# A change to a kernel

A Trainium2 kernel in Tile. Each change is traced through the code before it is run; then its result is given, and at the end why.

## The inputs

From the reference program:

~~~python
D_MODEL = 1024
BATCH = 1
SEQ = 1024
DEPTH = 1
DEC_BATCH = 1
DEC_SEQ = 256
PAST_LEN = 128
D_PLE = 256
D_CONV = D_MODEL // 2
D_RWKV = D_MODEL // 2
HEAD_SIZE = 64
N_HEADS = D_RWKV // HEAD_SIZE
LORA_W = 64
LORA_A = 64
LORA_G = 128
D_FF = 11 * D_MODEL // 4
NORM_EPS = 1e-6
GN_EPS = HEAD_SIZE * 1e-5
IN_SIZES = (D_CONV, D_CONV, D_CONV, D_RWKV, D_RWKV, D_RWKV,
            LORA_W + LORA_A, LORA_W + LORA_A, LORA_G, D_MODEL, D_MODEL)
IN_COLS = sum(IN_SIZES)
kernel_name = 'hybrid_bidir_conv_rwkv7_encoder'
_drawn_inputs = setup_inputs
def setup_inputs(seed: int = 0) -> dict:
    key = jax.random.key(seed)
    ks = iter(jax.random.split(key, 48))
    L = DEPTH
    def nrm(shape, scale):
        return scale * jax.random.normal(next(ks), shape, jnp.float32)
    def gain(shape):
        return 1.0 + nrm(shape, 0.05)
    return {
        'x_prompt': nrm((BATCH, SEQ, D_MODEL), 1.0),
        'x_sample': nrm((DEC_BATCH, DEC_SEQ, D_MODEL), 1.0),
        'p_prompt': nrm((DEPTH, BATCH, SEQ, D_PLE), 1.0),
        'p_sample': nrm((DEPTH, DEC_BATCH, DEC_SEQ, D_PLE), 1.0),
        'norm_mix_pre': gain((L, D_MODEL)),
        'norm_mix_post': gain((L, D_MODEL)),
        'norm_ffn_pre': gain((L, D_MODEL)),
        'norm_ffn_post': gain((L, D_MODEL)),
        'norm_ple_post': gain((L, D_MODEL)),
        'w_in': nrm((L, D_MODEL, IN_COLS), D_MODEL ** -0.5),
        'conv_w': nrm((L, 3, D_CONV), 3 ** -0.5),
        'conv_b': nrm((L, D_CONV), 0.02),
        'w_branch_a': nrm((L, D_CONV, D_MODEL), D_CONV ** -0.5),
        'shift_mu': jax.random.uniform(next(ks), (L, 2, LORA_W + LORA_A), jnp.float32, 0.2, 0.8),
        'decay_w0': -3.0 + nrm((L, 2, D_RWKV), 1.5),
        'decay_w2': nrm((L, 2, LORA_W, D_RWKV), 0.1),
        'iclr_a0': nrm((L, 2, D_RWKV), 0.5),
        'iclr_a2': nrm((L, 2, LORA_A, D_RWKV), LORA_A ** -0.5),
        'gate_g2': nrm((L, LORA_G, D_RWKV), LORA_G ** -0.5),
        'k_k': 0.85 + nrm((L, D_RWKV), 0.05),
        'k_a': 1.0 + nrm((L, D_RWKV), 0.05),
        'r_k': nrm((L, N_HEADS, HEAD_SIZE), 0.1),
        'gn_w': gain((L, D_RWKV)),
        'gn_b': nrm((L, D_RWKV), 0.02),
        'w_branch_b': nrm((L, D_RWKV, D_MODEL), D_RWKV ** -0.5),
        'w_out': nrm((L, D_MODEL, D_MODEL), D_MODEL ** -0.5),
        'w_up': nrm((L, D_MODEL, 2 * D_FF), D_MODEL ** -0.5),
        'ffn_conv_w': nrm((L, 3, 2 * D_FF), 3 ** -0.5),
        'ffn_conv_b': nrm((L, 2 * D_FF), 0.02),
        'w_down': nrm((L, D_FF, D_MODEL), D_FF ** -0.5),
        'w_ple': nrm((L, D_PLE, D_MODEL), D_PLE ** -0.5),
        'w_ple_gate': nrm((L, D_MODEL, D_MODEL), D_MODEL ** -0.5),
    }
def setup_inputs(seed=0):
    import zlib
    import numpy as np
    out = dict(_drawn_inputs(seed))
    spreads = {}
    factors = {'conv_b': 4.466,
     'decay_w2': 3.699,
     'k_k': 3.633,
     'k_a': 3.395,
     'gn_w': 3.322,
     'gn_b': 8.0,
     'ffn_conv_b': 3.845}
    for name, (base, spread) in spreads.items():
        noise = np.random.default_rng([zlib.crc32(name.encode()), seed]).standard_normal(out[name].shape)
        drawn = base * np.exp(spread * noise) if base else spread * noise
        out[name] = __import__('jax').numpy.asarray(drawn.astype(out[name].dtype))
    for name, factor in factors.items():
        out[name] = (out[name] * factor).astype(out[name].dtype)
    return out
~~~

## The kernel

This version passes the check below. Parts that the changes do not touch are left out, as marked.

~~~python
import numpy as np
import concourse.bass as bass
import concourse.tile as tile
from concourse import mybir
F32 = mybir.dt.float32
F32R = mybir.dt.float32r
AF = mybir.ActivationFunctionType
ALU = mybir.AluOpType
PSUM = bass.MemoryType.PSUM
DRAM = bass.MemoryType.DRAM
D = 1024
T = 1280
NT = 10
NCH = 20
DC = 512
# ... lines 16 to 20 left out
OFF = dict(hc=0, b=512, c=1024, r=1536, k=2048, v=2560, zf=3072, zb=3200, gd=3328,
           gc=3456, gr=4480)
C_ID = 0
C_MQ = (128, 192)
C_MS = (256, 320)
C_IND = 384
C_EARLY = C_IND + 32
C_SCAN = C_EARLY
C_BO = C_SCAN + 1300
C_WI = C_BO + 128
C_N = C_WI + 256
def constants():
# ... lines 33 to 37 left out
    c[:, C_MQ[0]:C_MQ[0] + 64] = s <= t
    c[:, C_MS[0]:C_MS[0] + 64] = s < t
    c[:, C_MQ[1]:C_MQ[1] + 64] = s >= t
    c[:, C_MS[1]:C_MS[1] + 64] = s > t
    c[:, C_SCAN:C_SCAN + 1300] = (np.arange(1300) % 65 != 0)[None, :]
    wi = np.zeros((128, 8, 32))
    for r in range(4):
# ... lines 45 to 51 stand in the diff
class B:
    def __init__(self, tc, I, O):
        self.tc, self.nc, self.I, self.O = tc, tc.nc, I, O
    def sb(self, pool, shape, dt=F32, tag=None, bufs=None):
        kw = {} if bufs is None else dict(bufs=bufs)
        return pool.tile(shape, dt, name=tag, tag=tag, **kw)
    def split(self, x, hi, lo, lo_eng=None, hi_eng=None):
        nc = self.nc
        (hi_eng or nc.scalar).copy(hi, x)
        (lo_eng or nc.vector).tensor_tensor(lo, x, hi.bitcast(F32), ALU.subtract)
    def weight(self, pool, src, tag, bufs, lo_eng=None, raws=2, dma=None):
        nc = self.nc
        K, M = src.shape
        kt = K // 128
        raw = self.sb(pool, [128, kt, M], F32, "raw", raws)
        lo = self.sb(pool, [128, kt, M], F32R, tag + "l", bufs)
        hi = self.sb(pool, [128, kt, M], F32R, tag + "h", bufs)
        (dma or nc.sync).dma_start(raw, src.rearrange("(k p) m -> p k m", p=128))
        self.split(raw, hi, lo, lo_eng)
        return hi, lo
    def mm3(self, out, nk, st, mv, start=True, stop=True):
        nc = self.nc
        for k in range(nk):
            sh, sl = st(k)
# ... lines 76 to 84 left out
    def newton(self, pool, ms, s, n, tag, V, R=None):
# ... lines 86 to 101 left out
def build(tc, I, O, dbg=None, upto=99):
    b = B(tc, I, O)
    nc = tc.nc
    sb = b.sb
    V, A, G, PE, SP = nc.vector, nc.scalar, nc.gpsimd, nc.tensor, nc.sync
    def tok(name, i, n=1):
        if i < 8:
# ... lines 109 to 122 stand in the diff
    open_pools = {}
    def pool(name, bufs=1, space=None, side=None, waits=None):
        kw = {}
        if waits is not None:
            kw["reuse_waits"] = waits
        if space is not None:
            kw["space"] = space
        if side is not None:
            kw["side"] = side
        cm = tc.tile_pool(name=name, bufs=bufs, **kw)
        p = cm.__enter__()
        open_pools[id(p)] = cm
        return p
    def close(*ps):
        for p in ps:
# ... lines 138 to 145 stand in the diff
    d_yc = dram([DC, T], "d_yc")
    d_th = [dram([D, T], "d_thc"), dram([D, T], "d_thr")]
    d_x1 = dram([T, D], "d_x1")
    d_u2 = dram([D, 512], "d_u2")
    d_t1 = dram([512, T // 2], "d_t1")
    d_c = dram([2 * (N0 + 2), 128, 512], "d_c")
    d_act = dram([FF, T], "d_act")
    cp = pool("cp")
    cst = sb(cp, [128, C_EARLY], F32, "cst")
    ident = cst[:, C_ID:C_ID + 128]
    ind = cst[:, C_IND:C_IND + 32]
    bon = sb(cp, [128, NT, 8], F32, "bon")
    up = pool("up", side="left")
    U = sb(up, [128, 8, 2, T], F32R, "U")
    class Pin:
        def __init__(self, e):
            self.e = e
        def __getattr__(self, nm):
            f = getattr(self.e, nm)
            return lambda *a, **k: tc.keep_in_program_order(f(*a, **k))
    free = PE, V, A, G, SP
    PE, V, A, G, SP = (Pin(e) for e in free)
    pmm = pool("pmm", 2, PSUM)
    pt = pool("pt", 3, PSUM)
    psm = pool("psm", 1, PSUM)
    wp = pool("wp", 1, side="right")
    wq = pool("wq", 1, side="right")
    pend = sb(wq, [128, 2, 4, NCH], F32, "pend")
    p1 = pool("p1", 1, side="right")
    PADS = (1, 513, 1027)
    SEQP = ((1, 1024), (1027, 256))
    ucm = lambda t0, n: (lambda k: (U[:, k, 0, t0:t0 + n], U[:, k, 1, t0:t0 + n]))
    def w_in(off, m=128):
        return I["w_in"][0, :, off:off + m]
    def mm3(out, st_, mv, k, last):
        (sh, sl), (mh, ml) = st_, mv
        PE.matmul(out, sh, mh, start=k == 0, stop=False)
        PE.matmul(out, sh, ml, start=False, stop=False)
        PE.matmul(out, sl, mh, start=False, stop=k == last)
    sides = []
    soon = []
    def side(fs):
        sides.extend(fs)
    def run_side(n=1000, qs=(soon, sides)):
        for q in qs:
            while q and n > 0:
                q.pop(0)()
                n -= 1
    class Block:
        parts, us, ahead, every = 1, 13.0, 4, 4
# ... lines 196 to 201 left out
        def split(self, _):
            self.w = sb(wp, [128, 8, 128], F32R, "wh", 2), sb(wp, [128, 8, 128], F32R, "wl", 2)
            A.copy(self.w[0], self.raw)
            yield
            self.low.tensor_tensor(self.w[1], self.raw, self.w[0].bitcast(F32), ALU.subtract)
        def units(self):
# ... lines 208 to 210 left out
            for (t0, n), po in zip(TTS, PADS):
                ps = sb(pmm, [128, 512], F32, "mm")[:, 0:n]
                for k in range(8):
                    mm3(ps, (hi[:, k, :], lo[:, k, :]), ucm(t0, n)(k), k, 7)
                    yield n / 512 * 0.65
                self.evac(ps, t0, n, po)
            if self.done:
                self.done()
    class Pair:
        parts, us, ahead, every = 2, 26.0, 36, 2
# ... lines 221 to 226 left out
        def units(self):
            for x in self.blocks:
                x.begin()
            for p, q in ((0, 0), (1, 0), (0, 1), (0, 2), (1, 1), (1, 2)):
                x, (t0, n), po = self.blocks[p], TTS[q], PADS[q]
                ps = sb(pmm, [128, 512], F32, "mm")[:, 0:n]
                for k in range(8):
                    mm3(ps, (x.w[0][:, k, :], x.w[1][:, k, :]), ucm(t0, n)(k), k, 7)
                    yield n / 512 * 0.65
                x.evac(ps, t0, n, po)
                if q == 2:
                    x.done()
    class VBlock:
        parts, us, ahead, every = 4, 52.0, 112, 8
        def __init__(self):
            self.raw, self.w = [], []
        def load(self, p):
            par, kb = p // 2, p % 2
            src = I["w_in"][0, :, OFF["v"]:OFF["v"] + DC].rearrange("(k p) (h q v) -> q k p h v", p=128, q=2, v=64)[par]
            raw = sb(wp, [128, 4, 256], F32, "raw", 2)
            for k in range(4):
                SP.dma_start(raw[:, k, :].rearrange("p (h v) -> p h v", v=64), src[kb * 4 + k])
            self.raw.append(raw)
        def split(self, p):
# ... lines 251 to 256 left out
            A.copy(hi, self.raw[p])
            yield
            V.tensor_tensor(lo, self.raw[p], hi.bitcast(F32), ALU.subtract)
            self.w.append((hi, lo))
        def units(self):
            for par, i2 in [(0, 0), (1, 0)] + [(par, i2) for par in range(2) for i2 in range(1, 5)]:
                ps = sb(pmm, [128, 2, 256], F32, "mm")
                for j in range(2):
                    tk = slice((2 * i2 + j) * 128, (2 * i2 + j + 1) * 128)
                    for k in range(8):
                        hi, lo = self.w[2 * par + k // 4]
                        mm3(ps[:, j, :], (U[:, k, 0, tk], U[:, k, 1, tk]), (hi[:, k % 4, :], lo[:, k % 4, :]), k, 7)
                        if (par, i2, j) == (0, 0, 0) and k in (1, 3):
                            fill.prepare()
# ... lines 271 to 277 stand in the diff
            self.left = left
            self.q = [(x, p) for x in items for p in range(x.parts)]
            self.nl = self.ns = self.planned = 0
            self.early = {}
            self.since = 0.0
        def load_next(self):
            if self.nl < len(self.q):
# ... lines 285 to 316 left out
        def run(self, us):
            self.debt += us
            while self.debt > 0:
                self.step()
        def step(self):
            t = self.unit()
            if t is not None:
                self.debt -= t
                self.since += t
                if self.since > self.pace:
                    run_side(1)
# ... lines 328 to 332 left out
    zs, ks, kks, kns, rs_, S1 = {}, {}, {}, {}, {}, {}
    def z_block(d):
        def begin():
            S1["z", d] = sb(p1, [128, 1284], F32, "t5", 3)
            for c in (0, 1025, 1026, 1283):
                G.memset(S1["z", d][:, c:c + 1], 0.0)
        def ev(ps, t0, n, po):
            A.copy(S1["z", d][:, po:po + n], ps)
        def done():
            z = S1["z", d]
            zw, za = sb(p1, [128, T], F32R, f"zw{d}"), sb(p1, [128, T], F32R, f"za{d}")
            z32 = sb(p1, [128, T], F32, "o5", 4)
# ... lines 345 to 349 left out
            lo, hi = slice(0, 64), slice(64, 128)
            fs += [lambda: A.activation(z32[lo], z32[lo], AF.Tanh),
                   lambda: A.copy(zw[lo], z32[lo]),
                   lambda: V.tensor_tensor(zw[hi], z32[lo], zw[lo].bitcast(F32), ALU.subtract),
                   lambda: A.copy(za[hi], z32[hi]),
                   lambda: V.tensor_tensor(za[lo], z32[hi], za[hi].bitcast(F32), ALU.subtract)]
            side(fs)
            zs[d] = zw, za
        x = Block(OFF["zf" if d == 0 else "zb"], ev, begin, done)
        x.low = G
        return x
    def gd_block():
        def begin():
            S1["g32"] = sb(p1, [128, T], F32, "t5", 3)
        def ev(ps, t0, n, po):
            A.activation(S1["g32"][:, t0:t0 + n], ps, AF.Tanh, scale=0.5)
        def done():
            g = S1["g32"]
            gh, gl = sb(p1b, [128, T], F32R, "k", 2), sb(p1b, [128, T], F32R, "gl")
            S1["g"] = gh, gl
            side([lambda: V.tensor_scalar(g, g, 0.5, 0.5, ALU.mult, ALU.add),
                  lambda: A.copy(gh, g),
                  lambda: V.tensor_tensor(gl, g, gh.bitcast(F32), ALU.subtract)])
        return Block(OFF["gd"], ev, begin, done)
    def g_out(i):
        gh, gl = S1["g"]
        tk = slice(i * 128, (i + 1) * 128)
        ps = sb(pt, [128, DC], F32, "tp")
        mm3(ps, (gh[:, tk], gl[:, tk]), S1["g2"], 0, 0)
# ... lines 379 to 389 stand in the diff
        def ev(ps, t0, n, po):
            A.copy(ks[hp][:, t0:t0 + n], ps)
        def done():
            def square():
                kk = kks[hp] = sb(p1b, [128, T], F32, "kk", 2)
# ... lines 395 to 417 stand in the diff
        def ev(ps, t0, n, po):
            A.copy(rs_[hp][:, t0:t0 + n], ps)
        return Block(OFF["r"] + hp * 128, ev, begin)
    def rk_prep(hp):
        def product():
            S1["rkk"] = sb(p1, [128, T], F32, "t5", 3)
            V.scalar_tensor_tensor(S1["rkk"], rs_[hp], pc("r_k", hp), ks[hp], ALU.mult, ALU.mult)
# ... lines 425 to 431 stand in the diff
            for r in range(2):
                SP.dma_start(raw[64 * r:64 * r + 64, w, :], I[nm][0, d])
    def lora_split(d):
        raw, hi, lo = S1["lw", d], sb(p1b, [128, 2, DC], F32R, f"lw{d}h"), sb(p1b, [128, DC], F32R, f"lw{d}l")
        lw.append((hi, lo))
        side([lambda: A.copy(hi, raw)] + [lambda w=w, x=slice(64 * w, 64 * w + 64): V.tensor_tensor(lo[x], raw[x, w], hi[x, w].bitcast(F32), ALU.subtract)
                                          for w in range(2)])
    def lora(d, hp, which):
        hs, rows = slice(hp * 128, (hp + 1) * 128), slice(64 * which, 64 * which + 64)
        run_side()
        ps = sb(psm, [128, 3 * 512], F32, "sm")
        z = zs[d][which]
        for t0, n in TTS:
            PE.matmul(ps[:, t0:t0 + n], lw[d][0][:, which, hs], z[:, t0:t0 + n], start=True, stop=False)
        for t0, n in TTS:
            PE.matmul(ps[:, t0:t0 + n], lw[d][1][rows, hs], z[rows, t0:t0 + n], start=False, stop=True)
        if which == 0:
            L = S1["L"] = sb(p1, [128, NCH, 65], F32, "o5", 4)
            lo = 1 if d == 0 else 0
            z0 = 0 if d == 0 else 64
            G.memset(L[:, :, z0:z0 + 1], 0.0)
            A.activation(L[:, :, lo:lo + 64], ps[:, 0:T].rearrange("p (c t) -> p c t", t=64), AF.Tanh,
                         bias=half[:, 4 * d + hp:4 * d + hp + 1], scale=0.5)
            Lf = L.rearrange("p c t -> p (c t)")
            Lv = Lf if d == 0 else Lf[:, ::-1]
            side([lambda: A.activation(L[:, :, lo:lo + 64], L[:, :, lo:lo + 64], AF.Identity, bias=1.0),
                  lambda: V.tensor_tensor_scan(Lv, cs1[:, 0:1300], Lv, 0.0, ALU.mult, ALU.add)])
        else:
            a = sb(p1, [128, T], F32, "o5", 4)
            A.activation(a, ps[:, 0:T], AF.Tanh, bias=half[:, 8 + 4 * d + hp:8 + 4 * d + hp + 1], scale=0.5)
            side(scaled_inputs(d, hp, S1["L"], a))
    def scaled_inputs(d, hp, L, a):
        S = {}
        inc, prv, end = (slice(1, 65), slice(0, 64), 64) if d == 0 else (slice(0, 64), slice(1, 65), 0)
        ch = lambda t: t.rearrange("p (c t) -> p c t", t=64)
        kk, r, k, kn = kks[hp], rs_[hp], ks[hp], kns[hp]
        def affine():
            S["kd"] = sb(p1, [128, T], F32, "o5", 4)
            A.activation(S["kd"], a, AF.Identity, scale=half[:, 16 + hp:17 + hp], bias=half[:, 20 + hp:21 + hp])
        def inverse():
            S["Pi"] = sb(wq, [128, T], F32, "cvy") if hp < 3 else sb(p1, [128, T], F32, "t5", 3)
            A.activation(ch(S["Pi"]), L[:, :, inc], AF.Exp, scale=EXPC / 2)
        def decay():
            S["P"] = sb(p1, [128, NCH, 65], F32, "o5", 4)
            A.activation(S["P"], L, AF.Exp, scale=-EXPC / 2)
# ... lines 477 to 482 left out
        def q_out():
            q = L.rearrange("p c t -> p (c t)")[:, 0:T]
            V.tensor_tensor(ch(q), ch(r), S["P"][:, :, inc], ALU.mult)
            to_in(d, "q", hp, q)
        def c_out():
            V.tensor_tensor(ch(S["Pi"]), ch(kk), S["P"][:, :, prv], ALU.mult)
            to_in(d, "c", hp, S["Pi"])
            A.copy(pend[:, d, hp, :], S["P"][:, :, end])
        return [affine, lambda: V.scalar_tensor_tensor(a, a, 1.0, kn, ALU.add, ALU.mult),
                lambda: V.tensor_tensor(S["kd"], S["kd"], k, ALU.mult), inverse, decay, k_out, b_out, q_out, c_out]
    cv = {}
    def conv(i):
        def begin_hc():
            cv["p"] = sb(wq, [128, 1284], F32, "cvp")
            for c in (0, 1025, 1026, 1283):
                G.memset(cv["p"][:, c:c + 1], 0.0)
        def begin_b():
            p = cv["p"]
            y = cv["y"] = sb(wq, [128, 1284], F32, "cvy")
            soon.extend([lambda: V.tensor_scalar(y[:, 1:1283], p[:, 1:1283], pc("conv_w", 4 + i), pc("conv_b", i), ALU.mult, ALU.add),
                  lambda: V.scalar_tensor_tensor(y[:, 1:1283], p[:, 0:1282], pc("conv_w", i), y[:, 1:1283], ALU.mult, ALU.add),
                  lambda: V.scalar_tensor_tensor(y[:, 1:1283], p[:, 2:1284], pc("conv_w", 8 + i), y[:, 1:1283], ALU.mult, ALU.add)])
        def ev_hc(ps, t0, n, po):
            A.copy(cv["p"][:, po:po + n], ps)
        def ev_c(ps, t0, n, po):
            V.tensor_tensor(cv["p"][:, po:po + n], ps, cv["p"][:, po:po + n], ALU.mult)
        def ev_b(ps, t0, n, po):
            run_side(3, (soon,))
            V.tensor_tensor(cv["y"][:, po:po + n], ps, cv["y"][:, po:po + n], ALU.mult)
            SP.dma_start(d_yc[i * 128:(i + 1) * 128, t0:t0 + n], cv["y"][:, po:po + n])
        return [Block(OFF["hc"] + i * 128, ev_hc, begin_hc), Block(OFF["c"] + i * 128, ev_c),
                Block(OFF["b"] + i * 128, ev_b, begin_b)]
    def gate(which, j):
# ... lines 516 to 522 stand in the diff
        items += [k_block(hp), r_block(hp)]
    items += [gate(0, 0), gate(1, 0)]
    items[-1].ahead, items[-1].every = 11, 2
    v_block = len(items)
    items.append(VBlock())
    for i in range(4):
        items += conv(i)
    for j in range(1, 8):
        items += [gate(0, j), gate(1, j)]
    left = sum(x.us for x in items)
# ... lines 533 to 536 left out
    class Branch:
        parts, us, ahead, every = 1, 6.4, 2, 3
        def __init__(self, which, j):
            self.which, self.j = which, j
        def load(self, _):
            self.raw = sb(wp, [128, 4, 128], F32, "raw", 2)
            SP.dma_start(self.raw, I[("w_branch_a", "w_branch_b")[self.which]][0, :, self.j * 128:(self.j + 1) * 128].rearrange("(k p) m -> p k m", p=128))
        def split(self, _):
            self.w = sb(wp, [128, 4, 128], F32R, "wh", 2), sb(wp, [128, 4, 128], F32R, "wl", 2)
            A.copy(self.w[0], self.raw)
            yield
            V.tensor_tensor(self.w[1], self.raw, self.w[0].bitcast(F32), ALU.subtract)
        def gate(self):
            if self.which == 0:
                self.th = sb(ab, [128, T], F32, "aj", 3)
            else:
                self.th = sb(wq, [128, T], F32, ("cvy", "cvp")[self.j % 2])
            SP.dma_start(self.th, d_th[self.which][self.j * 128:(self.j + 1) * 128, :])
        def units(self):
            (hi, lo), th, j = self.w, self.th, self.j
            for q, (t0, n) in enumerate(TTS):
                xh, xl = br[self.which][q]
# ... lines 559 to 562 left out
                t = th[:, t0:t0 + n]
                V.scalar_tensor_tensor(t, t, 1.0, ps, ALU.add, ALU.mult)
                if self.which == 1:
                    a, mh, ml = br["a", j].th[:, t0:t0 + n], MG[q][:, j, 0, :], MG[q][:, j, 1, :]
                    side([lambda t=t, a=a: V.tensor_tensor(t, t, a, ALU.add),
                          lambda t=t, mh=mh: A.copy(mh, t),
                          lambda t=t, mh=mh, ml=ml: V.tensor_tensor(ml, t, mh.bitcast(F32), ALU.subtract)])
            if self.which == 0:
                br["a", j] = self
            else:
                run_side()
# ... lines 574 to 577 left out
    class Out:
        ahead, every = 4, 4
        def __init__(self, h, tiles, parts):
            self.h, self.tiles, self.parts, self.raw, self.us = h, tiles, parts, [], 0
        def load(self, p):
            raw = sb(wp, [128, 2, 512], F32, "raw", 2)
            SP.dma_start(raw, I["w_out"][0, p * 256:p * 256 + 256, self.h * 512:self.h * 512 + 512].rearrange("(k p) m -> p k m", p=128))
            self.raw.append(raw)
        def split(self, p):
# ... lines 587 to 590 left out
            A.copy(hi, self.raw[p])
# ... lines 592 to 602 left out
    def half_out(i, h):
        q = min(i // 4, 2)
        tk = slice(i * 128 - TTS[q][0], (i + 1) * 128 - TTS[q][0])
        hs = slice(h * 512, (h + 1) * 512)
        ps = sb(pm4, [128, 512], F32, "m", 6)
# ... lines 608 to 618 left out
        A.activation(ps, ps, AF.Square, accum_out=br["ss", i][:, h:h + 1])
# ... lines 620 to 625 left out
        xs, S = xss[i], {}
# ... lines 627 to 682 left out
    AT = {0: ("a", 0), 1: ("a", 1), 5: ("a", 2), 3: ("a", 3), 4: ("b", 0), 2: ("b", 1), 6: ("b", 2)}
    def sums(dst, i, n, t1, t2):
# ... lines 685 to 695 left out
        def mix():
            V.tensor_tensor(b11, b12, b11, ALU.subtract)
            V.tensor_tensor(b12, b22, b12, ALU.subtract)
            V.tensor_tensor(b22, b22, b11, ALU.subtract)
            V.tensor_tensor(b21, b21, b22, ALU.subtract)
# ... lines 701 to 706 left out
        for which in range(2):
# ... lines 708 to 718 left out
    go = fill.run
# ... lines 720 to 723 left out
    PC, at = {}, 0
# ... lines 725 to 735 left out
    def root(i):
        if i < NT:
            s = S1["s", i] = sb(p0, [128, 1], F32, "s", 3)
            A.activation(s, S1["ms", i], AF.Sqrt)
            S1["rs", i] = b.newton(p0, S1["ms", i], s, 1, f"n0{i % 3}", V if i == 0 else G, V)
    def scale(i):
        if i < NT:
            S1["xs", i] = sb(p0, [128, D], F32, "xs", 2)
            V.scalar_tensor_tensor(S1["xs", i], X0[i], S1["rs", i], gmix, ALU.mult, ALU.mult)
    load_x0(0)
    SP.dma_start(cst[:, 0:128], I["consts"][:, 0:128])
    SP.dma_start(gmix, I["norm_mix_pre"].broadcast_to((128, D)))
# ... lines 748 to 751 left out
    junk = sb(p1, [128, D], F32, "o5", 4)
    warm = sb(p0, [128, 1], F32, "warm")
    G.memset(warm, 1.0)
# ... lines 755 to 766 left out
    for i in range(NT):
# ... lines 768 to 770 left out
        if i == 2:
            SP.dma_start(cst[:, 128:], I["consts"][:, 128:C_EARLY])
            for name, n in (("conv_w", 12), ("conv_b", 4), ("shift_mu", 2), ("decay_w0", 8),
                            ("iclr_a0", 8), ("k_k", 4), ("k_a", 4), ("r_k", 4)):
                ap = I[name]
# ... lines 776 to 782 left out
        for j in range(2):
            ps = sb(pt, [128, 4, 128], F32, "tp")
            for k in range(4):
                PE.transpose(ps[:, k, :], S1["xs", i][:, (4 * j + k) * 128:(4 * j + k + 1) * 128], ident)
            uh = U[:, 4 * j:4 * j + 4, 0, i * 128:(i + 1) * 128]
            A.copy(uh, ps)
            pss.append((ps, uh))
        for j, (ps, uh) in enumerate(pss):
# ... lines 791 to 796 left out
        if i == 6:
            ps = sb(pt, [128, 4, 128], F32, "tp")
            PE.transpose(ps[:, 0, 0:at], prow[0:at, :], ident[0:at, 0:at])
# ... lines 800 to 803 left out
        if i == 6:
            raw = sb(p0, [128, DC], F32, "sm", 1)
            for par in range(2):
                SP.dma_start(raw[:, par * 256:(par + 1) * 256].rearrange("p (h v) -> p h v", v=64),
                             I["gate_g2"][0].rearrange("k (h p v) -> p k h v", p=2, v=64)[par])
        if i == 9:
            S1["g2"] = sb(p1, [128, DC], F32R, "g2h"), sb(p1, [128, DC], F32R, "g2l")
            A.copy(S1["g2"][0], raw)
            V.tensor_tensor(S1["g2"][1], raw, S1["g2"][0].bitcast(F32), ALU.subtract)
        go((0, 0, 0, 2.6, 2.6, 2.6, 2.5, 2.6, 2.6, 2.6)[i])
    close(p0)
    p1b = pool("p1b", 1, side="right")
    cs1 = sb(p1b, [128, 1300], F32, "cs1")
    SP.dma_start(cs1, I["consts"][:, C_SCAN:C_BO])
    def mix(n, jobs):
        for us, j in jobs:
            go(us)
            j()
        fill.until(n + 1)
    fill.until(2)
    lora_load(0)
    lora_load(1)
    fill.pace = 0.6
    js = [(0.7, lambda i=i: g_out(i)) for i in range(NT)]
# ... lines 828 to 843 stand in the diff
    run_side()
    close(p1b, p1, psm, pt)
    pg = pool("pg", 4, PSUM, waits="tile")
    pa = pool("pa", 1, PSUM, waits="tile")
    wg = pool("wg", 1, side="right", waits="tile")
    wk = pool("wk", 1, side="right", waits="tile")
    sb(wk, [128, 8, 128], F32, "K", 1)
    LS = [sb(wk, [128, 3, 8, 64], F32, f"LS{i}") for i in range(4)]
    ZL = {}
    MT = [sb(wk, [128, 8, 64], F32, f"MT{i}") for i in range(2)]
    steps = [(0, g) for g in range(10)] + [(1, g) for g in (7, 6, 5, 4, 3, 2, 1, 0, 9, 8)]
    N = len(steps)
    st = {}
    vv = lambda t, g, par: t[par, g * 128:(g + 1) * 128, :].rearrange("(c t) m -> t c m", c=2)
    u4 = lambda t: t.rearrange("p (h c) t -> p h c t", c=2)
    halves = [slice(0, 64), slice(64, 128)]
    def load_k(n):
# ... lines 861 to 876 stand in the diff
    def load_v(n):
        if n >= N:
            return
        d, g = steps[n]
        SV = st[n]["SV"] = sb(wk, [128, 2, 2, 4, 64], F32, "SV", 2)
        if n in (0, 8, 10, 18):
            for par in range(2):
                V.memset(SV[halves[par], chunks(n)[0], par], 0.0)
        for par in range(2):
            SP.dma_start(SV[halves[1 - par], :, par].rearrange("t c h v -> t c (h v)"), vv(d_v, g, par))
    def a_gram(n, h):
        d, g = steps[n]
        S = st[n]
# ... lines 890 to 894 left out
        K, L, Zl, AT = S["K"], LS[n % 4], ZL[n % 3], S["AT"]
        bc = lambda c: cst[:, c:c + 64].unsqueeze(1).broadcast_to((128, 4, 64))
        MS, MQ = bc(C_MS[d]), bc(C_MQ[d])
        pss = [sb(pg, [128, 4, 128], F32, "g") for par in range(2)]
        us = slice(4 * h, 4 * h + 4)
        for u in range(4):
            for par in range(2):
                rw = halves[par]
                PE.matmul(pss[par][:, u, :], K[rw, 4 * h + u, :], L[rw, par::2 - par, 4 * h + u, :], start=True, stop=True)
        cc, qc = slice(0, 64), slice(64, 128)
        for par in range(2):
            rw, ow, co, qo, ps = halves[par], halves[1 - par], par * 64, (1 - par) * 64, pss[par]
            V.tensor_tensor(AT[rw, us], ps[rw, :, cc], MS[rw], ALU.mult)
            V.tensor_tensor(L[ow, par, us], ps[ow, :, cc], MS[ow], ALU.mult)
            V.tensor_tensor(Zl[:, par, us, qo:qo + 64], ps[:, :, qc], MQ, ALU.mult)
# ... lines 910 to 913 left out
    def a_t(n):
        K, Zl = st[n]["K"], ZL[n % 3]
        pss = [sb(pg, [128, 8, 64], F32, "g") for par in range(2)]
        for u in range(8):
            for par in range(2):
                PE.transpose(pss[par][:, u, :], K[halves[par], u, :], ident[halves[par], halves[par]])
        for par in range(2):
            A.copy(Zl[:, par, :, par * 64:par * 64 + 64], pss[par])
    def load_u(n):
        Ut = st[n]["U"] = sb(wk, [128, 32, 32], F32, "U", 2)
        for r in range(4):
            SP.dma_start(Ut[r * 32:(r + 1) * 32], st[n]["dA"])
        st[n]["W"] = sb(wk, [128, 8, 32], F32, "W", 2)
        SP.dma_start(st[n]["W"], I["consts"][:, C_WI:C_N].rearrange("p (c j) -> p c j", c=8))
    def b_inv(n):
        d, g = steps[n]
        S = st[n]
        Ut = S["U"]
        W = S["W"]
        for i in (range(31) if d == 0 else range(31, 0, -1)):
            cs = slice(0, i // 4 + 1) if d == 0 else slice(i // 4, 8)
            js = slice(i + 1, 32) if d == 0 else slice(0, i)
            nc_, nj = cs.stop - cs.start, js.stop - js.start
            tm = sb(wk, [128, 8, 32], F32, "tm", 1)
            G.tensor_tensor(tm[:, cs, js], W[:, cs, i:i + 1].broadcast_to((128, nc_, nj)),
                            Ut[:, i:i + 1, js].broadcast_to((128, nc_, nj)), ALU.mult)
            G.tensor_tensor(W[:, cs, js], W[:, cs, js], tm[:, cs, js], ALU.add)
    def quads(d):
        b1, b2 = (0, 1) if d == 0 else (1, 0)
        c1, c2 = slice(b1 * 32, b1 * 32 + 32), slice(b2 * 32, b2 * 32 + 32)
        r1 = [slice(par * 64 + b1 * 32, par * 64 + b1 * 32 + 32) for par in range(2)]
        r2 = [slice(par * 64 + b2 * 32, par * 64 + b2 * 32 + 32) for par in range(2)]
        return c1, c2, r1, r2
    def b_out(n):
        W = st[n]["W"]
        dW = st[n]["dW"] = dr.tile([32, 32, 32], F32, name="dW", tag="dW", bufs=2)
        for r in range(4):
            SP.dma_start(dW.rearrange("u (c r) j -> r u c j", r=4)[r], W[r * 32:(r + 1) * 32])
    def b_back(n):
        d, g = steps[n]
        Mt, dW = MT[n % 2], st[n]["dW"]
# ... lines 955 to 958 left out
        for par in range(2):
# ... lines 960 to 966 left out
        for par in range(2):
            V.transpose(Dm[r1[par]], MT[n % 2][r1[par], :, c1])
    def b_x2(n):
        d, g = steps[n]
        S = st[n]
        c1, c2, r1, r2 = quads(d)
        ps = sb(pg, [128, 4, 128], F32, "g")[:, 0:2, :].rearrange("p a (b j) -> p (a b) j", j=32)
# ... lines 974 to 977 left out
        for par in range(2):
# ... lines 979 to 981 left out
        S, Mt = st[n], MT[n % 2]
        c1, c2, r1, r2 = quads(d)
        ps = sb(pg, [128, 4, 128], F32, "g")[:, 0:2, :].rearrange("p a (b j) -> p (a b) j", j=32)
# ... lines 985 to 987 left out
        for par in range(2):
# ... lines 989 to 991 left out
    def c_p1(n, ci):
        S, c = st[n], chunks(n)[ci]
        SV, L = S["SV"], LS[n % 4]
        ps1 = sb(pa, [128, 4, 64], F32, "p1")
        for hp in range(4):
# ... lines 997 to 1002 left out
        S, c = st[n], chunks(n)[ci]
        Sc = S["Sc"] = sb(wk, [128, 4, 64], F32, "Sc", 1)
        for par in range(2):
            A.copy(Sc[halves[par]], S["SV"][halves[par], c, par])
    def c_sa(n, ci):
        S, c = st[n], chunks(n)[ci]
        SV, Mt, L = S["SV"], MT[n % 2], LS[n % 4]
        ps2 = sb(pa, [128, 4, 64], F32, "p1")
        psy = S["psy"] = sb(pa, [128, 4, 64], F32, "y")
        for hp in range(4):
# ... lines 1013 to 1018 left out
        for par in range(2):
# ... lines 1020 to 1022 left out
        S, order = st[n], chunks(n)
# ... lines 1024 to 1027 left out
            ps3 = sb(pa, [128, 4, 64], F32, "p1")
# ... lines 1029 to 1037 left out
        for hp in range(4):
# ... lines 1039 to 1048 left out
    for t, nm in ((gnw, "gn_w"), (gnb, "gn_b")):
        for par in range(2):
# ... lines 1051 to 1056 left out
        for t, src in zip(t4, (d_y[0], d_y[1], d_v, d_g)):
# ... lines 1058 to 1122 left out
    def gap(us, g=0):
# ... lines 1124 to 1178 left out
    pt = pool("pt3", 2, PSUM)
    ab = pool("ab", 1, side="right")
    pair = lambda nm, n: (sb(ab, [128, 4, n], F32R, nm + "h"), sb(ab, [128, 4, n], F32R, nm + "l"))
    br[0] = [pair(f"yc{q}", n) for q, (t0, n) in enumerate(TTS)]
    br[1] = [pair(f"ob{q}", n) for q, (t0, n) in enumerate(TTS)]
    def stage_yc(i):
        yc = sb(ab, [128, T], F32, "aj", 3)
        SP.dma_start(yc, d_yc[i * 128:(i + 1) * 128, :])
        fs = []
        for q, (t0, n) in enumerate(TTS):
            fs += [lambda q=q, t0=t0, n=n: A.copy(br[0][q][0][:, i, :], yc[:, t0:t0 + n]),
                   lambda q=q, t0=t0, n=n: V.tensor_tensor(br[0][q][1][:, i, :], yc[:, t0:t0 + n], br[0][q][0][:, i, :].bitcast(F32), ALU.subtract)]
# ... lines 1191 to 1194 left out
    go(4.0)
    fill.pace = 0.3
    side(ycs[0] + [lambda: ycs.append(stage_yc(3))] + ycs[1] + [lambda: load_ob(0, 2)] + ycs[2] + [lambda: load_ob(2, 2)])
    side([lambda i=i: ycs[3][i]() for i in range(6)] + rest(group_norm(gl_g, gl_t)) + [lambda: load_ob(4, 4)])
    obs = {}
    def load_ob(i, n):
        while n > 0:
            if i < 4 or i == 6:
                o = sb(ab, [128, T], F32, "aj", 3) if i < 4 else sb(wq, [128, T], F32, "cvp")
                w, ts = 2, (o[:, 0:512], o[:, 512:1024])
            else:
                w, ts = 1, (sb(wq, [128, DC], F32, "gth", 2) if i > 7 else sb(wg, [128, DC], F32, ("gnw", "gnb")[i % 2]),)
            for j, t in enumerate(ts):
# ... lines 1208 to 1210 left out
    def stage_ob(i):
        q = min(i // 4, 2)
        tk = slice(i * 128 - TTS[q][0], (i + 1) * 128 - TTS[q][0])
        ps = sb(pt, [128, 4, 128], F32, "tp")
        for k in range(4):
            PE.transpose(ps[:, k, :], obs[i][:, k * 128:(k + 1) * 128], ident)
        hi, lo = (t[:, :, tk] for t in br[1][q])
        A.copy(hi, ps)
        V.tensor_tensor(lo, ps, hi.bitcast(F32), ALU.subtract)
    fill.until(first_branch)
    run_side()
    fill.pace = 0.6
    close(up)
    gp = pool("gp", 1, side="left")
    fcol = sb(gp, [128, 176], F32, "fcol")
    MGb = sb(gp, [128, 8, 2, 256], F32R, "MGb")
    ga, gb = pool("ga", 1, side="left"), pool("gb", 1, side="left")
    MG += [sb(ga, [128, 8, 2, 512], F32R, "MG0"), sb(gb, [128, 8, 2, 512], F32R, "MG1"), MGb]
# ... lines 1229 to 1235 stand in the diff
            br["i", 0, 1].gate()
        if i == 3:
            br["i", 0, 2].gate()
        if i == 7:
            br["i", 1, 1].gate()
        go(0.9)
# ... lines 1242 to 1244 left out
    SP.dma_start(gpost, I["norm_mix_post"].broadcast_to((128, D)))
    SP.dma_start(gffn, I["norm_ffn_pre"].broadcast_to((128, D)))
    fill.until(first_out)
    close(pt)
# ... lines 1249 to 1258 left out
    TILES = (slice(0, 4), slice(4, 10))
# ... lines 1260 to 1262 left out
    def load_up(v):
        if v < NV:
            raws[v] = []
            for vb in range(2):
                c = (visits[v][0] + vb * NK) * 128
                src = I["w_up"][0, :, c:c + 128].rearrange("(k p) m -> p k m", p=128)
                if v == 2 and vb == 0:
                    raws[v].append(S2)
# ... lines 1271 to 1273 left out
                SP.dma_start(r, src)
                raws[v].append(r)
    def left(g, between=lambda: None):
# ... lines 1277 to 1288 left out
        A.copy(c[:, 0], x)
# ... lines 1290 to 1297 left out
    def block(v, i):
        hi, lo = blocks[v, i] = sb(wp, [128, 8, 128], F32R, "wh", 2), sb(wp, [128, 8, 128], F32R, "wl", 2)
        if isinstance(raws[v][i], list):
            for h, r in enumerate(raws[v][i]):
# ... lines 1302 to 1415 left out
    ps = sb(pmm, [128, 512], F32, "mm")
# ... lines 1417 to 1422 left out
    gr = pool("gr", 1, side="left", waits="tile")
    gb = pool("gb0", 1, side="left", waits="tile")
# ... lines 1425 to 1441 left out
    u5 = pool("u5", 1, side="right", waits="tile")
# ... lines 1443 to 1457 left out
    one, two = lambda: run_side(1), lambda: run_side(2)
    for v in range(N0):
        for at in plain(v, one):
# ... lines 1461 to 1473 left out
        for at in plain(v, two):
# ... lines 1475 to 1501 left out
    for v in range(NP, NV):
# ... lines 1503 to 1513 left out
        if v == NV - 3:
            close(gb)
            gb = pool("gd", 1, side="left", waits="tile")
# ... lines 1517 to 1528 left out
    p5 = pool("p5", 1, side="right", waits="tile")
# ... lines 1530 to 1594 left out
    M = {}
# ... lines 1596 to 1618 left out
            ps = sb(pm, [128, 4, 128], F32, "tp", 2)[:, 0:n]
# ... lines 1620 to 1666 left out
        for h, ps in enumerate(pss):
# ... lines 1668 to 1714 left out
def kernel(**inputs):
# ... lines 1716 to 1718 left out
    arrays, I, O = {}, {}, {}
    for name in _INS:
        a = np.ascontiguousarray(inputs[name])
        arrays[f"in_{name}"] = a
        I[name] = nc.dram_tensor(f"in_{name}", a.shape, mybir.dt.from_np(a.dtype), kind="ExternalInput").ap()
    c = constants()
    arrays["in_consts"] = c
    I["consts"] = nc.dram_tensor("in_consts", c.shape, F32, kind="ExternalInput").ap()
    for name, shape in _OUTS:
        O[name] = nc.dram_tensor(f"out_{name}", shape, F32, kind="ExternalOutput").ap()
# ... lines 1729 to 1732 left out
~~~

## The check

Each version is built for the chip and then run in the instruction-level simulator with its race detector on. The run must end, and the outputs must be finite and agree with the reference within bounds. A version can fail by a data race, a semaphore race, a deadlock, NaN or inf, wrong values, a read of memory that it has not written, or a refusal by the build. The simulator fills memory that was never written with NaN and refuses most reads of bytes that still belong to an earlier tile. Tile gives a tile its slot at its first write; tiles of one tag take their slots in the order in which the code first writes them, while other ready work may be reordered; a deadlock over slots is found when the kernel is built.

## Change 1, to the kernel above

~~~diff
--- before.py
+++ after.py
@@ -45,7 +45,7 @@
         for cc in range(8):
             wi[r * 32:(r + 1) * 32, cc, 4 * cc + r] = 1
     c[:, C_WI:C_WI + 256] = wi.reshape(128, 256)
-    c[:, C_BO:C_BO + 128] = p[:, None] // 64 == p[None, :] // 64
+    c[:, C_BO:C_BO + 128] = p[:, None] % 32 == p[None, :] // 64
     c[:64, C_IND] = 1
     c[64:, C_IND + 1] = 1
     return c
@@ -109,14 +109,7 @@
             return I[name + "_prompt"][0, i * 128:(i + n) * 128, :]
         return I[name + "_sample"][0, (i - 8) * 128:(i - 8 + n) * 128, :]
     def to_in(d, nm, hp, t):
-        if nm in ("c", "q"):
-            x = 128 * (nm == "q")
-            SP.dma_start(d_cq[d][hp * 128:(hp + 1) * 128, :, x:x + 128], t.rearrange("p (g t) -> p g t", t=128))
-            return
-        dst = d_bk[d].rearrange("m g (c x) -> m (g c) x", c=2)
-        for par in range(2):
-            rows, x = 64 * par, 64 * (par if nm == "b" else 1 - par)
-            SP.dma_start(dst[hp * 128 + rows:hp * 128 + rows + 64, :, x:x + 64], t[rows:rows + 64].rearrange("p (c t) -> p c t", t=64))
+        SP.dma_start(d_in[nm, d][hp * 128:(hp + 1) * 128, :], t)
     def dump(name, ap):
         if dbg is not None and name in dbg:
             SP.dma_start(dbg[name], ap)
@@ -138,8 +131,7 @@
             open_pools.pop(id(p)).__exit__(None, None, None)
     dr = pool("dr", 1, DRAM)
     dram = lambda shape, tag: dr.tile(shape, F32, name=tag, tag=tag)
-    d_bk = [dram([DC, NT, 256], f"d_bk{d}") for d in range(2)]
-    d_cq = [dram([DC, NT, 256], f"d_cq{d}") for d in range(2)]
+    d_in = {(nm, d): dram([DC, T], f"d_{nm}{d}") for nm in "bkcq" for d in range(2)}
     d_v, d_g = dram([2, T, 256], "d_v"), dram([2, T, 256], "d_g")
     d_y = [dram([2, T, 256], f"d_y{d}") for d in range(2)]
     d_ob = dram([T, DC], "d_ob")
@@ -271,7 +263,7 @@
                         yield 0.33
                 vt = sb(wq, [128, 2, 256], F32, "gth", 2)
                 A.copy(vt, ps)
-                SP.dma_start(d_v[par, i2 * 256:(i2 + 1) * 256, :].rearrange("(j p) m -> p j m", p=128), vt)
+                A.dma_start(d_v[par, i2 * 256:(i2 + 1) * 256, :].rearrange("(j p) m -> p j m", p=128), vt)
     class Fill:
         def __init__(self, items, left):
             self.items, self.at, self.cur, self.debt, self.pace = items, 0, None, 0.0, 0.9
@@ -379,11 +371,12 @@
         gt = sb(wq, [128, DC], F32, "gth", 2)
         A.copy(gt, ps)
         SP.dma_start(d_g[:, tk, :].rearrange("q t m -> t q m"), gt.rearrange("t (q m) -> t q m", q=2))
-    def by_head(x):
+    def head_sums(x, starts, w):
         ps = sb(pt, [128, 512], F32, "tp")
-        for i in range(NT):
-            PE.matmul(ps[:, 2 * i:2 * i + 2], x[:, i * 128:(i + 1) * 128], ind[:, 0:2], start=True, stop=True)
-        return ps[:, 0:2 * NT].rearrange("p (i q) -> p i q", q=2)
+        for i, t in enumerate(starts):
+            n = min(w, T - t)
+            PE.matmul(ps[32 * i:32 * i + 32, 0:n], ind, x[:, t:t + n], start=True, stop=True)
+        return ps
     def k_block(hp):
         def begin():
             ks[hp] = sb(p1b, [128, T], F32, "k", 2)
@@ -395,23 +388,23 @@
                 A.activation(kk, ks[hp], AF.Identity, scale=pc("k_k", hp))
                 S1["kk2"] = sb(p1, [128, T], F32, "t5", 3)
                 A.activation(S1["kk2"], kk, AF.Square)
-            side([square])
+            soon.append(square)
         return Block(OFF["k"] + hp * 128, ev, begin, done)
     def kk_sum(hp):
-        run_side()
-        r = S1["rn"] = sb(p1, [128, NT, 2], F32, "rn")
-        V.tensor_scalar(r, by_head(S1["kk2"]), 1e-24, None, ALU.max)
+        run_side(1, (soon,))
+        ps, r = head_sums(S1["kk2"], (0, 428, 852), 428), S1["kk2"][0:96, 0:428]
+        V.tensor_scalar(r, ps[0:96, 0:428], 1e-24, None, ALU.max)
         V.reciprocal(r, r)
-        rb = S1["kk2"].rearrange("p (i q c) -> p i q c", q=2, c=64)
-        side([lambda i=i, n=n: A.copy(rb[:, i:i + n], r[:, i:i + n].unsqueeze(3).broadcast_to((128, n, 2, 64)))
-              for i, n in ((0, 5), (5, 5))])
     def kk_norm(hp):
         run_side()
-        ps = sb(psm, [128, 3 * 512], F32, "sm")
-        for i in range(NT):
-            PE.transpose(ps[:, i * 128:(i + 1) * 128], S1["kk2"][:, i * 128:(i + 1) * 128], ident)
-        kns[hp] = sb(p1, [128, T], F32, "t5", 3)
-        V.scalar_tensor_tensor(kns[hp], ps[:, 0:T], -0.5, kks[hp], ALU.mult, ALU.mult)
+        ps = sb(psm, [128, 3, 512], F32, "sm")[:, :, 0:428]
+        for i in range(3):
+            rows = slice(32 * i, 32 * i + 32)
+            PE.matmul(ps[:, i], S1["sel"][rows], S1["kk2"][rows, 0:428], start=True, stop=True)
+        kn = kns[hp] = sb(p1, [128, T], F32, "t5", 3)
+        two = lambda t: t[:, 0:856].rearrange("p (i t) -> p i t", i=2)
+        V.scalar_tensor_tensor(two(kn), ps[:, 0:2], -0.5, two(kks[hp]), ALU.mult, ALU.mult)
+        V.scalar_tensor_tensor(kn[:, 856:T], ps[:, 2, 4:428], -0.5, kks[hp][:, 856:T], ALU.mult, ALU.mult)
     def r_block(hp):
         def begin():
             rs_[hp] = sb(p1b, [128, T], F32, "gl") if hp % 2 else sb(wq, [128, T], F32, "cvp")
@@ -425,7 +418,18 @@
         side([product])
     def bonus(hp):
         run_side()
-        V.tensor_copy(bon.rearrange("p i (q h) -> p i q h", q=2)[:, :, :, hp], by_head(S1["rkk"]))
+        ps, y = head_sums(S1["rkk"], range(0, T, 384), 384), S1["rkk"]
+        side([lambda: A.copy(y[:, 0:128], ps[:, 0:128]), lambda: A.copy(y[0:96, 128:384], ps[0:96, 128:384])])
+    def bonus_t(hp):
+        run_side()
+        ps = sb(pt, [128, 4, 128], F32, "tp")
+        bv = bon.rearrange("p i (q h) -> p i q h", q=2)[:, :, :, hp]
+        for j in range(3):
+            n = 4 if j == 0 else 3
+            PE.transpose(ps[:, j, 0:32 * n], S1["rkk"][0:32 * n, j * 128:(j + 1) * 128], ident[0:32 * n, 0:32 * n])
+        for j in range(3):
+            n = 4 if j == 0 else 3
+            V.tensor_copy(bv[:, j::3], ps[:, j, 0:32 * n].rearrange("p (q x) -> p q x", x=32)[:, :, 0:2])
     def lora_load(d):
         raw = S1["lw", d] = sb(p1, [128, 2, DC], F32, "o5", 4)
         for w, nm in enumerate(("decay_w2", "iclr_a2")):
@@ -516,7 +520,7 @@
         def ev(ps, t0, n, po):
             t = sb(wq, [128, 512], F32, "gth", 2)
             A.activation(t[:, 0:n], ps, AF.Tanh, scale=0.5)
-            SP.dma_start(d_th[which][j * 128:(j + 1) * 128, t0:t0 + n], t[:, 0:n])
+            A.dma_start(d_th[which][j * 128:(j + 1) * 128, t0:t0 + n], t[:, 0:n])
         return Block(OFF["gc" if which == 0 else "gr"] + j * 128, ev)
     items = [Pair(z_block(0), z_block(1)), gd_block()]
     for hp in range(4):
@@ -828,16 +832,18 @@
     for d in range(2):
         js.insert(3 + 4 * d, (0.7, lambda d=d: lora_split(d)))
     mix(2, [(3.0, run_side)] + js)
+    sel = S1["sel"] = sb(p1, [128, DC], F32, "g2h")[:, 0:128]
+    SP.dma_start(sel, I["consts"][:, C_BO:C_WI])
     fill.pace = 0.85
     rates = lambda d, hp: [(0.9, lambda: lora(d, hp, 0)), (1.5, lambda: lora(d, hp, 1))]
     for hp in range(4):
         if hp > 0:
             rk_prep(hp - 1)
-            mix(2 + 2 * hp, rates(0, hp - 1) + [(8.5, lambda: bonus(hp - 1))])
+            mix(2 + 2 * hp, rates(0, hp - 1) + [(5.5, lambda: bonus(hp - 1)), (2.5, lambda: bonus_t(hp - 1))])
         mix(3 + 2 * hp, (rates(1, hp - 1) if hp > 0 else [(2.4, run_side)])
-            + [(3.0, lambda: kk_sum(hp)), (5.0, lambda: kk_norm(hp))])
+            + [(1.6, lambda: kk_sum(hp)), (5.5, lambda: kk_norm(hp))])
     rk_prep(3)
-    for us, j in rates(0, 3) + [(6.0, lambda: bonus(3)), (0.9, lambda: lora(1, 3, 0)), (2.6, lambda: lora(1, 3, 1))]:
+    for us, j in rates(0, 3) + [(4.5, lambda: bonus(3)), (1.5, lambda: bonus_t(3)), (0.9, lambda: lora(1, 3, 0)), (2.6, lambda: lora(1, 3, 1))]:
         go(us)
         j()
     go(8.0)
@@ -861,16 +867,22 @@
         if n < N:
             d, g = steps[n]
             st[n] = dict(K=sb(wk, [128, 8, 128], F32, "K", 1))
-            (A if n == 0 else SP).dma_start(st[n]["K"].rearrange("p (h c) x -> p h (c x)", c=2), d_bk[d][:, g, :].rearrange("(h p) x -> p h x", p=128))
+            K = st[n]["K"].rearrange("p (h c) x -> p h c x", c=2)
+            for par in range(2):
+                for c in range(2):
+                    for nm in "bk":
+                        x = 64 * (par if nm == "b" else 1 - par)
+                        src = d_in[nm, d][:, (2 * g + c) * 64:(2 * g + c + 1) * 64].rearrange("(h p) t -> p h t", p=128)
+                        (G if n == 0 else SP).dma_start(K[halves[par], :, c, x:x + 64], src[halves[par]])
     def load_l(n):
         if n < N:
             d, g = steps[n]
-            src = d_cq[d][:, g, :].rearrange("(h p) x -> p h x", p=128)
+            c, q = (d_in[nm, d][:, g * 128:(g + 1) * 128].rearrange("(h p) x -> p h x", p=128) for nm in "cq")
             L = [LS[n % 4][:, i].rearrange("p (h c) t -> p h (c t)", c=2) for i in range(3)]
-            e = A if n == 0 else SP
+            e = G if n == 0 else SP
             for par in range(2):
-                e.dma_start(L[par][halves[par]], src[halves[par], :, 0:128])
-            e.dma_start(L[2], src[:, :, 128:256])
+                e.dma_start(L[par][halves[par]], c[halves[par]])
+            e.dma_start(L[2], q)
     load_k(0)
     load_l(0)
     load_l(1)
@@ -1229,7 +1241,7 @@
     br["i", 0, 0].gate()
     load_ob(8, 2)
     br["i", 1, 0].gate()
-    go(1.5)
+    go(4.0)
     for i in range(NT):
         stage_ob(i)
         if i == 1:
~~~

### Trace

1. Hunks in order.
- `constants`: the `C_BO` block changes from `p[:, None] // 64 == p[None, :] // 64` to `p[:, None] % 32 == p[None, :] // 64`.
- `to_in`: one DMA into `d_in[nm, d]`.
- DRAM: `d_bk`, `d_cq` replaced by eight `[512, 1280]` tiles.
- VBlock: the `d_v` store moves to the `A` queue.
- `by_head` becomes `head_sums`: `ind` stationary, output in 32-partition strips of a `pt` tile.
- `k_block.done`: `square` goes to `soon`.
- `kk_sum`, `kk_norm`: sums kept in `kk2[0:96, 0:428]`, broadcast by `sel` into `psm` `[128, 3, 512]`.
- `bonus`, new `bonus_t`: `rkk`, `pt`, `bon`.
- `gate`: the `d_th` store moves to `A`.
- `sel` loaded under tag "g2h" in `p1`; pacing numbers change.
- `load_k`, `load_l`: read `d_in`; n == 0 on `G`.
- `go(4.0)`.

2. `head_sums` for kk. Starts 0, 428, 852 with w = 428 give n = 428, 428, min(428, 428) = 428; the last read ends at 1280. `ind` is `[128, 32]`, column 0 set on partitions 0-63, column 1 on 64-127, the rest presumably zero (the lines creating `c` are left out). Output row 32i+q holds the sum of head q. All matmuls have K = 128 and write different quadrants of one bank: column tiles. The Trainium skill, PSUM page, says different column tiles may use one bank together, while different row tiles may not. `V` reads `ps[0:96, 0:428]`, exactly the written region. Rows with a zero sum become 1e-24, reciprocal 1e24, finite in fp32.

3. `kk_norm`. `sel[p, m] = 1` where p % 32 == m // 64, so within strip i row 0 feeds columns 0-63 and row 1 columns 64-127; other rows give 0 × 1e24 = 0. Is there a row-tile collision? The three matmuls are row tiles 0, 32, 64, and `ps[:, i]` of `[128, 3, 512]` fp32 is bank i of the tile, 2 KiB each, so three separate banks. Both operands start at partition 32i. Tokens: `two(kn)` covers 0-427 from bank 0 and 428-855 from bank 1; bank 2 starts at token 852, so columns 4:428 are tokens 856-1279, 424 elements, matching `kn[:, 856:T]`. The scale 1/sum × −0.5 × kk equals the old formula. `sel` is plain fp32 from `consts[:, C_BO:C_WI]`, 128 columns.

4. Slot of `sel`. Tag "g2h" has one slot in `p1`, held by `S1["g2"][0]`. Its last readers are the ten `g_out` calls, all inside `mix(2, [(3.0, run_side)] + js)`, which precedes the `sel` DMA. The old tile can be released before the new write, so no cycle forms. 512 × 4 bytes equals the old size.

5. `square` in `soon`. `kk_sum` runs `run_side(1, (soon,))`. Is the popped entry `square`, or is `S1["kk2"]` stale? `conv` entries also use `soon`, but conv blocks come after VBlock. Item indices: Pair 0, gd 1, k0 2, r0 3, k1 4, r1 5. `mix(2 + 2*hp, …)` ends in `fill.until(3 + 2*hp)`, which finishes k_block(hp) before `mix(3 + 2*hp)`. `lora` or the `run_side` job drains `soon` before `kk_sum`, so `square` has run by then. How far `go` advances the fill depends on `until` and `unit`, which are left out.

6. Slot order on "t5" (3 slots) and "kk" (2 slots): `square` now runs earlier than queued side work, since `run_side` takes `soon` first. Trip hp = 1: live in its course are kns[0], `rkk` (written by `product`, queued at `rk_prep(0)`, run in the `go(0.9)` before `lora(0,0,0)`), and `kk2` for hp 1. Three slots. `rkk` ends at `bonus_t(0)`; kns[1] takes its slot in `kk_norm(1)`. At trip 2 kns[0] is dead after the `lora(1,0,1)` side work, `kk2` after `kk_norm(1)`: kns[1], `rkk`, `kk2` are live, again three. For hp = 3, `Pi` takes t5 beside kns[3] and `rkk`: three, and the second `Pi` follows `bonus_t(3)`. The count holds.

7. `bonus`. Starts 0, 384, 768, 1152 give n = 384, 384, 384, 128; strip 3 is at partition 96, columns 0:128. The copies read `ps[:, 0:128]` and `ps[0:96, 128:384]`, all written. The copies overwrite `rkk` after the matmuls read it; same tile, tracked. `ps` holds a "tp" slot (3 slots) until the side copies run, which `bonus_t` forces with `run_side()` before taking its own tile.

8. `bonus_t`. j = 0 transposes `[128, 128]`; j = 1, 2 transpose `[96, 128]` with `ident[0:96, 0:96]`. All start at partition 0, so one row tile position, into disjoint columns of one bank, no accumulation. Strip q, column block j is token 384q + 128j + t, tile i = 3q + j; `bv[:, j::3]` has 4, 3, 3 entries, i = 0,3,6,9 / 1,4,7 / 2,5,8, matching n. Column 32q + {0,1} is head parity, matching the `q` axis of `bv`. Shapes `[128, n, 2]` agree.

9. `load_k`. Old layout: `d_bk[m, (g c), x]` with x offset 64·par for b and 64·(1−par) for k, rows 64·par of each hp block. The new code places chunk 2g + c of `d_in[nm, d]` into `K[halves[par], :, c, x:x+64]` with the same x. Source `[64, 4, 64]`, destination `[64, 4, 64]`. Eight DMAs cover par × c × two x halves: the whole of K. Largest g = 9: columns up to 20 × 64 = 1280. Each DMA carries 256 runs, small for the GpSimd queue. Same dtype on both sides.

10. `load_l`: c and q for tokens 128g to 128g+127, `[64, 4, 128]` and `[128, 4, 128]`, as before. Writers: `to_in` for all four hp and both d, in phase 1; `k_out` and `b_out` are left out, but the old branch shows they pass "k" and "b" with a `[128, T]` tile. The tiles belong to pool `dr`, so the reads wait on the stores, as for `d_v`.

11. `G` and `A` queue moves. `G` at n == 0 depends only on the `d_in` stores and on released pool space, all earlier in the program. The `A.dma_start` follows the `A.copy` or activation writing its source; a tile dependency orders it, not the queue. The next user of the "gth" slot waits for the DMA, which is already issued earlier on `A`, so no cycle.

12. `go(4.0)` advances the Branch stream before `stage_ob(0)`. At 6.4 per item, 4.0 stays within the first item, which the order of `gate()` calls shows to be which = 0, j = 0; its `th` is loaded and it reads `br[0]`, staged before `first_branch`. `br[1]` is not reached before the loop. Later, the stream is 2.5 further on: total 4.0 + 9 × 0.9 = 12.1 before the last `stage_ob`, within two items of 6.4 if both are which = 0, whose gate `br["i", 0, 1]` comes at i == 1. The item order is left out.

13. Weighing. No fault was found in the printed lines. The riskiest new access is the three row-tile matmuls in `kk_norm`, closed by `sb(psm, [128, 3, 512], …)` giving each its own bank. Residual risks: the pacing change of step 12 reaching `br[1]` early, and slot order under the new pacing. The forecast is a pass.

Verdict before the run: it passes the check (chance of passing: 77 in 100).

### Result

The version passed the check.

## Why change 1 passed

A near version failed with a data race:

~~~text
PsumBankConflict: PSUM bank conflict (core 0): PE WRITE(sm_1012) and the earlier PE WRITE(sm_1012) both use PSUM bank 5, partitions 0-31, and nothing orders them: the earlier instruction is PE instruction #449 and engine PE is only synchronized with PE instructions through #424. PSUM collision: two Tensor Engine matmuls from different row tiles (stationary operands at SBUF partitions 0 and 32, tiling mode 32x128) write the same PSUM bank quadrant (partitions 0-127 and 0-127) without ordering. The PE array runs different row tiles of one tiling mode concurrently; on trn2 this is NRT error 1004 (PSUM_COLLISION) at 4 or more fp32 columns per matmul and silently wrong sums at 1-2 columns.
[cut]
~~~

From that version to this one (the hunks that bear on the fault; 2 others are left out):

~~~diff
--- before.py
+++ after.py
@@ -393,15 +393,17 @@
     def kk_sum(hp):
         run_side(1, (soon,))
-        ps, r = head_sums(S1["kk2"], 320), S1["kk2"][:, 0:320]
-        V.tensor_scalar(r, ps[:, 0:320], 1e-24, None, ALU.max)
+        ps, r = head_sums(S1["kk2"], (0, 428, 852), 428), S1["kk2"][0:96, 0:428]
+        V.tensor_scalar(r, ps[0:96, 0:428], 1e-24, None, ALU.max)
         V.reciprocal(r, r)
     def kk_norm(hp):
         run_side()
-        ps = sb(psm, [128, 3 * 512], F32, "sm")
-        for i, lo, n in ((0, 0, 320), (1, 320, 192), (2, 640, 320), (3, 960, 64), (1, 512, 128), (3, 1024, 256)):
+        ps = sb(psm, [128, 3, 512], F32, "sm")[:, :, 0:428]
+        for i in range(3):
             rows = slice(32 * i, 32 * i + 32)
-            PE.matmul(ps[:, lo:lo + n], S1["sel"][rows], S1["kk2"][rows, lo - 320 * i:lo - 320 * i + n], start=True, stop=True)
-        kns[hp] = sb(p1, [128, T], F32, "t5", 3)
-        V.scalar_tensor_tensor(kns[hp], ps[:, 0:T], -0.5, kks[hp], ALU.mult, ALU.mult)
+            PE.matmul(ps[:, i], S1["sel"][rows], S1["kk2"][rows, 0:428], start=True, stop=True)
+        kn = kns[hp] = sb(p1, [128, T], F32, "t5", 3)
+        two = lambda t: t[:, 0:856].rearrange("p (i t) -> p i t", i=2)
+        V.scalar_tensor_tensor(two(kn), ps[:, 0:2], -0.5, two(kks[hp]), ALU.mult, ALU.mult)
+        V.scalar_tensor_tensor(kn[:, 856:T], ps[:, 2, 4:428], -0.5, kks[hp][:, 856:T], ALU.mult, ALU.mult)
     def r_block(hp):
         def begin():
~~~

The easiest place to break was the broadcast in `kk_norm`. Its matmuls take `S1["sel"][rows]`, 32 rows each, so they run in different PE row tiles. The Trainium skill, "PSUM — Partial Sum Buffer", states that different row tiles may not use one bank at the same time; the message gives the same rule, and the two agree on error 1004.

The near version laid tokens out flat in `[128, 3 * 512]`. Tuple `(0, 0, 320)` wrote columns 0-319 from partition 0, and `(1, 320, 192)` wrote columns 320-511 from partition 32, both in the tile's first bank. That is the only bank holding that pair, and it matches "stationary operands at SBUF partitions 0 and 32" on `sm_1012`. Columns 512-1023 likewise mixed row tiles 64, 96 and 32; the message shown does not report them.

This version keeps the row-tile matmuls but uses three strips, `(0, 428, 852)`, and writes `ps[:, i]` of `sb(psm, [128, 3, 512], F32, "sm")[:, :, 0:428]`. Each strip has its own 512-column bank. Three strips of 428 give 1284 columns for 1280 tokens; `ps[:, 2, 4:428]` skips the repeated tokens 852-855. A chip run of this version: not run.

The trace in hindsight. Step 3 decided it: it asked whether row tiles 0, 32 and 64 share a bank and closed the question with the `[128, 3, 512]` shape, the very line that differs from the failing version.

Some steps rested on left-out lines: step 2 on the zero fill of `c`, steps 5 and 6 on `until` and `unit`, step 10 on `k_out` and `b_out`. Step 12 guessed the item order from the `gate()` calls and took `us` = 6.4 as the sum of unprinted yields. The pass settles, for the simulator, the two doubts of step 13: `go(4.0)` caused no read of `br[1]` ahead of its writes, and the "t5" slot order builds without deadlock.

To carry over. When a change issues matmuls whose operands start at different 32-partition offsets, map each output's column range to its 512-column PSUM bank and its partitions to their quadrants, and check that no bank quadrant receives writes from two row tiles of one tiling mode without ordering; disjoint columns within the bank are not enough.
